# A change to a kernel

A Trainium2 kernel in Tile for eight cores. Each change is traced through the code before it is run; then its result is given, and at the end why.

## The inputs

From the reference program:

~~~python
D_MODEL = 1024
BATCH = 1
SEQ = 1024
DEPTH = 1
N_META = 16
Q_BLOCK = 128
ATT_HEADS = 8
ATT_KV_HEADS = 2
HEAD_DIM = 64
ATT_W = ATT_HEADS * HEAD_DIM
KV_W = ATT_KV_HEADS * HEAD_DIM
IDX_HEADS = 8
IDX_DIM = 64
TOPK_MAX = 256
ROPE_THETA = 10000.0
CONV_W = D_MODEL // 2
CONV_K = 3
D_FF = 256 * ((8 * D_MODEL // 3 + 255) // 256)
LN_EPS = 1e-5
DEEPNORM_ALPHA = (2.0 * DEPTH) ** 0.25
DEEPNORM_BETA = (8.0 * DEPTH) ** -0.25
PROJ_WIDTHS = (ATT_W, KV_W, KV_W, IDX_HEADS * IDX_DIM, IDX_DIM, IDX_HEADS,
               CONV_W, CONV_W, CONV_W, D_MODEL, D_MODEL)
PROJ_W = sum(PROJ_WIDTHS)
kernel_name = "hybrid_dsa_shortconv_macaron_deepnorm"
_drawn_inputs = setup_float32
def setup_float32(seed: int = 0) -> dict:
    key = jax.random.key(0)
    ks = jax.random.split(key, 20)
    f32 = jnp.float32
    def nrm(k, shape, fan_in, scale=1.0):
        return jax.random.normal(k, shape, f32) * (scale * fan_in ** -0.5)
    def gain(k):
        return 1.0 + 0.02 * jax.random.normal(k, (DEPTH, D_MODEL), f32)
    def bias(k):
        return 0.02 * jax.random.normal(k, (DEPTH, D_MODEL), f32)
    beta = DEEPNORM_BETA
    return {
        "x": jax.random.normal(ks[0], (BATCH, SEQ, D_MODEL), f32),
        "meta_tokens": jax.random.normal(ks[1], (N_META, D_MODEL), f32),
        "ffn1_w_gate": nrm(ks[2], (DEPTH, D_MODEL, D_FF), D_MODEL),
        "ffn1_w_up": nrm(ks[3], (DEPTH, D_MODEL, D_FF), D_MODEL),
        "ffn1_w_down": nrm(ks[4], (DEPTH, D_FF, D_MODEL), D_FF, beta),
        "ln1_g": gain(ks[5]),
        "ln1_b": bias(ks[6]),
        "w_in": nrm(ks[7], (DEPTH, D_MODEL, PROJ_W), D_MODEL),
        "conv_w": nrm(ks[8], (DEPTH, CONV_K, CONV_W), CONV_K),
        "w_att_out": nrm(ks[9], (DEPTH, ATT_W, D_MODEL), ATT_W, beta),
        "w_conv_out": nrm(ks[10], (DEPTH, CONV_W, D_MODEL), CONV_W, beta),
        "w_o": nrm(ks[11], (DEPTH, D_MODEL, D_MODEL), D_MODEL, beta),
        "ln2_g": gain(ks[12]),
        "ln2_b": bias(ks[13]),
        "ffn2_w_gate": nrm(ks[14], (DEPTH, D_MODEL, D_FF), D_MODEL),
        "ffn2_w_up": nrm(ks[15], (DEPTH, D_MODEL, D_FF), D_MODEL),
        "ffn2_w_down": nrm(ks[16], (DEPTH, D_FF, D_MODEL), D_FF, beta),
        "ln3_g": gain(ks[17]),
        "ln3_b": bias(ks[18]),
    }
def setup_float32(seed=0):
    import zlib
    import numpy as np
    out = dict(_drawn_inputs(seed))
    spreads = {}
    factors = {'meta_tokens': 6.29,
     'w_att_out': 2.788,
     'ln2_g': 2.864,
     'ln2_b': 2.72,
     'ln3_g': 2.875,
     'ln3_b': 2.903}
    for name, (base, spread) in spreads.items():
        noise = np.random.default_rng([zlib.crc32(name.encode()), seed]).standard_normal(out[name].shape)
        drawn = base * np.exp(spread * noise) if base else spread * noise
        out[name] = __import__('jax').numpy.asarray(drawn.astype(out[name].dtype))
    for name, factor in factors.items():
        out[name] = (out[name] * factor).astype(out[name].dtype)
    return out
def setup_inputs():
    return {k: jnp.asarray(v).astype(jnp.bfloat16) for k, v in setup_float32(0).items()}
~~~

## The kernel

This version passes the check below. Parts that the changes do not touch are left out, as marked.

~~~python
import ml_dtypes
import numpy as np
import concourse.bass as bass
import concourse.tile as tile
from concourse import mybir, dve_ops
from concourse.replica_groups import get_cc_xor_peer_info
A = mybir.AluOpType
AF = mybir.ActivationFunctionType
F32 = mybir.dt.float32
BF16 = mybir.dt.bfloat16
I32 = mybir.dt.int32
X = mybir.AxisListType.X
NM = 16
ALPHA = 2.0 ** 0.25
EPS = 1e-5
FFH = 1408
NEG = -1.0e30
TOPK = 256
CW = 64 + 64 + 4
EXT = 20
EOWN = 18
def input_shard_spec():
    return {
        "ffn1_w_gate": (None, None, "hbm"),
        "ffn1_w_up": (None, None, "hbm"),
        "ffn1_w_down": (None, "hbm", None),
    }
# ... lines 28 to 43 left out
    ident = np.eye(128, dtype=np.float32)
    causal = np.where(np.arange(1024)[None, :] > np.arange(1024)[:, None], NEG, 0.0).astype(ml_dtypes.bfloat16)
    return percore.reshape(8 * 128, CW), meta, ident, causal
def kernel(tc, ins, outs):
    with tc.manual_schedule(engines={mybir.EngineType.PE, mybir.EngineType.Activation, mybir.EngineType.DVE, mybir.EngineType.SP, mybir.EngineType.Pool}):
        _kernel(tc, ins, outs)
def _kernel(tc, ins, outs):
# ... lines 51 to 60 left out
    V, S, P, T = nc.vector, nc.scalar, nc.gpsimd, nc.tensor
# ... lines 62 to 67 left out
    ):
        def big():
            return ps.tile([128, 2, 512], F32, name="b2", tag="b2", bufs=3)
        def small(dt=F32):
            return ps.tile([128, 512 if dt == F32 else 1024], dt, name="b1", tag="b1", bufs=2)
        def warm(n, where=None):
            t = small()[:] if where is None else where()[:, 0, :]
            for _ in range(n):
                T.matmul(t, wz[:, 0:128], wz[:], start=True, stop=True)
        def wslot():
            return wp.tile([128, 4096], BF16, name="w", tag="w")
        wz = cp.tile([128, 512], BF16, name="wz")
        V.memset(wz[:], 0.0)
        warm(7)
        x_own = ap.tile([128, 1024], BF16, name="x_own")
        x_oth = ap.tile([128, 1024], BF16, name="x_oth", tag="scr0")
        x_ext = ap.tile([EXT, 1024], BF16, name="x_ext")
        ident_f = ap.tile([128, 128], F32, name="ident_f")
# ... lines 86 to 95 left out
        def hold(t, trig):
            if trig is not None:
                trig[0](t[0:1, 0:1], trig[1])
        def load_gu(wg, wu, c0, n, trig=None):
            t = wslot()
            hold(t, trig)
            v = t[:, 0:16 * n].rearrange("p (h k f) -> p h k f", h=2, k=8)
            nc.sync.dma_start(out=v[:, 0], in_=wg.rearrange("(k p) f -> p k f", p=128)[:, :, c0:c0 + n])
            nc.sync.dma_start(out=v[:, 1], in_=wu.rearrange("(k p) f -> p k f", p=128)[:, :, c0:c0 + n])
            return v
        def load_rows(w, r0, nr, trig=None):
            t = wslot()
            hold(t, trig)
            v = t[:, 0:nr * 1024].rearrange("p (k f) -> p k f", k=nr)
            nc.sync.dma_start(out=v, in_=w[r0 * 128:(r0 + nr) * 128, :].rearrange("(k p) f -> p k f", p=128))
            return v
        def load_win(c0, n, trig=None):
            t = wslot()
            hold(t, trig)
            v = t[:, 0:8 * n].rearrange("p (k f) -> p k f", k=8)
            nc.sync.dma_start(out=v, in_=w_in[:, :, c0:c0 + n])
            return v
        g1, u1, d1 = ins["ffn1_w_gate"][0], ins["ffn1_w_up"][0], ins["ffn1_w_down"][0]
        f1_gu = [(load_gu(g1, u1, 256 * i, min(256, FFH - 256 * i)), min(256, FFH - 256 * i)) for i in range(6)]
        f1_d = [load_rows(d1, 0, 4), load_rows(d1, 4, 4), load_rows(d1, 8, 3)]
        craw = cp.tile([44, 128], BF16, name="craw")
# ... lines 122 to 124 left out
        percore = cp.tile([128, CW], F32, name="percore")
        nc.sync.dma_start(out=percore[:], in_=percore_d[bass.ds(pid * 128, 128), :])
        metat = cp.tile([16, 128], F32, name="metat")
        nc.sync.dma_start(out=metat[:], in_=meta_d[:, :])
        selA, selB = percore[:, 129:130], percore[:, 130:131]
        rC = percore[:, 0:64]
        rS = percore[:, 64:128]
        w_kv = cp.tile([128, 8, 256], BF16, name="w_kv")
        nc.sync.dma_start(out=w_kv[:], in_=w_in[:, :, 512:768])
        w_ki = cp.tile([128, 8, 72], BF16, name="w_ki")
        nc.sync.dma_start(out=w_ki[:], in_=w_in[:, :, 1280:1352])
        def load_row(name, key):
            t = cp.tile([128, 1024], BF16, name=name, tag=name[0], bufs=2)
            nc.sync.dma_start(out=t[:], in_=ins[key][0:1, :].to_broadcast([128, 1024]))
            return t
        ident = cp.tile([128, 128], BF16, name="ident")
        V.tensor_copy(ident[:], ident_f[:])
        eps4 = cp.tile([128, 1], F32, name="eps4")
        V.memset(eps4[:], 4.0 * EPS)
        dum = cp.tile([128, 1], F32, name="dum")
        S.activation(dum[:], eps4[:], AF.Silu)
        ident4 = cp.tile([128, 4, 128], BF16, name="ident4")
        P.tensor_copy(ident4[:], ident[:].unsqueeze(1).to_broadcast([128, 4, 128]))
        onescol = cp.tile([128, 65], BF16, name="onescol")
        P.memset(onescol[:, 0:64], 0.0)
        P.memset(onescol[:, 64:65], 1.0)
        onesbf = cp.tile([128, 128], BF16, name="onesbf")
        P.memset(onesbf[:], 1.0 / 1024.0)
        pair_rcv = ap.tile([128, 2, 512], BF16, name="pair_rcv")
        pair_rcx = ap.tile([128, 8 * EOWN], BF16, name="pair_rcx")
        kiT = ap.tile([65, 1040], BF16, name="kiT")
        kT = [ap.tile([65, 1040], BF16, name=f"kT{g}") for g in range(2)]
        vall = ap.tile([128, 8, 130], BF16, name="vall")
        P.memset(kT[0][64:65, :], 1.0)
        P.memset(kiT[64:65, :], 0.0)
        qiT = ap.tile([65, 8, 128], BF16, name="qiT")
        P.memset(qiT[64:65, :, :], 0.0)
        P.memset(kT[1][64:65, :], 1.0)
        pair_snd = ap.tile([128, 2, 512], BF16, name="pair_snd", tag="xs")
        pair_snx = ap.tile([128, 8 * EOWN], BF16, name="pair_snx")
        vmsg = ap.tile([128, 2, 65], BF16, name="vmsg")
        P.memset(vmsg[:, :, 64:65], 1.0)
        vmeta = ap.tile([16, 2, 65], BF16, name="vmeta")
        P.memset(vmeta[:, :, 64:65], 1.0)
        ws = ap.tile([128, 32], F32, name="ws")
        for i in range(16):
            P.memset(ws[:, i:i + 1], 2.0 ** -i)
        iota8 = ap.tile([128, 9], F32, name="iota8")
# ... lines 173 to 176 left out
        with tc.collective(replica_groups=groups, shared_outs=shared, sems=7) as cc:
            xT = ap.tile([128, 8, 276], BF16, name="xT", tag="xT")
# ... lines 179 to 189 left out
            hT = ap.tile([128, 11, 276], BF16, name="hT", tag="pt")
            ft = 0
            for (w, n) in f1_gu:
                for j in range(n // 128):
# ... lines 194 to 197 left out
                    sg = ap2.tile([128, 512], BF16, name="sg")
# ... lines 199 to 202 left out
            def wd1(f):
                return f1_d[f // 4][:, f % 4, :]
            def pair_send(dst, src, sem):
                for arm in tc.SwitchCoreId([mybir.EngineType.Pool], n=128):
                    peer = get_cc_xor_peer_info(arm.logical % 128, 1, node_id_4=arm.node_id_4)
                    cc.remote_dma(dst, src, remote_sem=cc.sems[sem], pid=peer.peer_pid, routing_id=peer.peer_routing_id, dma_engine_mask=peer.peer_dma_mask)
                    n = bin(peer.peer_dma_mask).count("1")
                cc.wait_inc(cc.sems[sem], n, acquire=[dst])
# ... lines 211 to 228 left out
            pext = ap.tile([128, 8, EOWN], F32, name="pext")
# ... lines 230 to 232 left out
            ccol = cp.tile([128, 44], F32, name="ccol")
            S.copy(ccol[:], pcc[:, 0:44])
            g1c, b1c, g2c, b2c, cw = (ccol[:, 0:8], ccol[:, 8:16], ccol[:, 16:24], ccol[:, 24:32], ccol[:, 32:44])
            def ln_half(y, st, res, coef, src, h):
                sl = slice(h * 512, (h + 1) * 512)
                V.scalar_tensor_tensor(y[:, sl], res[:, sl], coef, src, op0=A.mult, op1=A.add)
                V.bn_stats(st[:, h, :], y[:, sl])
            def ln_finish(st, tagp):
                mv = ap.tile([128, 2], F32, name=tagp + "mv")
                V.bn_aggr(mv[:], st[:].rearrange("p a b -> p (a b)"))
                sd = ap.tile([128, 1], F32, name=tagp + "sd")
                S.activation(sd[:], mv[:, 1:2], AF.Sqrt, bias=eps4[:])
                rstd = ap.tile([128, 1], F32, name=tagp + "rs")
                V.reciprocal(rstd[:], sd[:])
                return mv[:, 0:1], rstd[:]
# ... lines 248 to 262 left out
            y1 = ap.tile([128, 1024], F32, name="y1", tag="f4b")
            st1 = ap.tile([128, 2, 6], F32, name="st1")
# ... lines 265 to 271 left out
            cpen = ap.tile([128, 1024], BF16, name="cpen", tag="cpen")
# ... lines 273 to 275 left out
            h1T = ap.tile([128, 8, EOWN + 128], BF16, name="h1T")
            ye = ap.tile([128, 8, EOWN], F32, name="ye")
# ... lines 278 to 281 left out
            yeb = ap.tile([128, 8, 2, EOWN], BF16, name="yeb")
# ... lines 283 to 287 left out
            cwd = ap.tile([128, 12, 128], BF16, name="cwd")
            P.tensor_tensor(cwd[:], ident[:].unsqueeze(1).to_broadcast([128, 12, 128]), cw.unsqueeze(2).to_broadcast([128, 12, 128]), op=A.mult)
            stx = ap.tile([128, 2 * EOWN], F32, name="stx")
            S.copy(stx[:], pst[:, 0:2 * EOWN])
            mean_e = stx[:, 0:EOWN]
            var_e = ap.tile([128, EOWN], F32, name="var_e")
# ... lines 294 to 296 left out
            sd_e = ap.tile([128, EOWN], F32, name="sd_e")
            S.activation(sd_e[:], var_e[:], AF.Sqrt, bias=eps4[:])
            rstd_e = ap.tile([128, EOWN], F32, name="rstd_e")
# ... lines 300 to 302 left out
            xn1 = ap.tile([128, 1024], BF16, name="xn1", tag="xn")
# ... lines 304 to 310 left out
            def own(k):
                return h1T[:, k, EOWN:EOWN + 128]
            def gate_mm(pg, w2, q4, js):
                for j in js:
                    for k in range(8):
                        T.matmul(pg[:, j * 128:(j + 1) * 128], w2[q4][:, k, j * 128:(j + 1) * 128], own(k), start=(k == 0), stop=(k == 7))
            def gate_tanh(pg, th, q4):
                S.activation(th[:, q4 * 4:q4 * 4 + 4, :], pg[:].rearrange("p (a b) -> p a b", a=4), AF.Tanh, scale=0.5)
            def gate_half(w2, th, q4):
                pg = small()
                gate_mm(pg, w2, q4, range(4))
                gate_tanh(pg, th, q4)
            pk = big()
            pq = big()
            def proj_k(k):
                T.matmul(pk[:, 0, 0:128], own(k), w_kv[:, k, 0:128], start=(k == 0), stop=False)
                T.matmul(pk[:, 0, 128:200], own(k), w_ki[:, k, :], start=False, stop=(k == 7))
                T.matmul(pk[:, 1, 0:128], own(k), w_kv[:, k, 128:256], start=(k == 0), stop=(k == 7))
            def proj_qi(k):
                T.matmul(pq[:, 0, :], own(k), w_qi[:, k, :], start=(k == 0), stop=(k == 7))
# ... lines 331 to 334 left out
            def rope(E, dst, src, nh, n, C, Sn, nm):
                s3 = src.rearrange("p (h d) -> p h d", h=nh)
                t1 = ap2.tile([128, 4, 64], F32, name=nm + "1", tag="rt1")
                E.tensor_tensor(t1[0:n, 0:nh, :], s3, C.unsqueeze(1).to_broadcast([n, nh, 64]), op=A.mult)
                t2 = ap2.tile([128, 4, 64], F32, name=nm + "2", tag="rt2")
                E.tensor_tensor(t2[0:n, 0:nh, 0:32], s3[:, :, 32:64], Sn[:, 0:32].unsqueeze(1).to_broadcast([n, nh, 32]), op=A.mult)
                E.tensor_tensor(t2[0:n, 0:nh, 32:64], s3[:, :, 0:32], Sn[:, 32:64].unsqueeze(1).to_broadcast([n, nh, 32]), op=A.mult)
                E.tensor_tensor(dst, t1[0:n, 0:nh, :], t2[0:n, 0:nh, :], op=A.add)
            kr = ap.tile([128, 3, 64], BF16, name="kr")
            rope(V, kr[:], pk[:, 0, 0:192], 3, 128, rC, rS, "rt")
            S.copy(vmsg[:, :, 0:64], pk[:, 1, 0:128].rearrange("p (g d) -> p g d", g=2))
            wi = ap.tile([128, 8], BF16, name="wi")
            S.activation(wi[:], pk[:, 0, 192:200], AF.Copy, scale=float(512.0 ** -0.5))
            kmsg = ap.tile([64, 3, 128], BF16, name="kmsg")
            for k in range(4, 8):
                proj_qi(k)
            thv = ap.tile([128, 8, 128], BF16, name="thv", tag="thv")
# ... lines 352 to 356 left out
            V.tensor_copy(kmsg[:, 2, :], tk[0:64, 256:384])
            S.copy(kmsg[:, 0:2, :], tk[0:64, 0:256].rearrange("p (a b) -> p a b", a=2))
            def r8(t):
                return t.rearrange("p (r c) -> p r c", r=8)
            i0 = cc.remote_dma_broadcast_einops(r8(kiT[0:64, 16:1040]), kmsg[:, 2, :], remote_sem=cc.sems[2], repeat="R p f -> S p R f")
            i1 = cc.remote_dma_broadcast_einops(r8(kT[0][0:64, 16:1040]), kmsg[:, 0, :], remote_sem=cc.sems[3], repeat="R p f -> S p R f")
            i2 = cc.remote_dma_broadcast_einops(r8(kT[1][0:64, 16:1040]), kmsg[:, 1, :], remote_sem=cc.sems[4], repeat="R p f -> S p R f")
            i3 = cc.remote_dma_broadcast_einops(vall[:], vmsg[:].rearrange("p g d -> p (g d)"), remote_sem=cc.sems[5], repeat="R p f -> S p R f")
            cc.wait_inc(cc.sems[2], i0, acquire=[kiT[:]])
            cc.wait_inc(cc.sems[3], i1, acquire=[kT[0][:]])
            cc.wait_inc(cc.sems[4], i2, acquire=[kT[1][:]])
            cc.wait_inc(cc.sems[5], i3, acquire=[vall[:]])
            diag = ap.tile([128, 8, 128], BF16, name="diag", tag="diag")
            P.tensor_tensor(diag[:], ident[:].unsqueeze(1).to_broadcast([128, 8, 128]), wi[:].unsqueeze(2).to_broadcast([128, 8, 128]), op=A.mult)
            w_u = load_win(1352, 512, (S.copy, kmsg[0:1, 0, 0:1]))
            w_gc = load_win(2376, 512)
            w_gb = load_win(1864, 512)
            w_co = load_rows(ins["w_conv_out"][0], 0, 4)
            w_ga = [load_win(2888, 512)]
            w_ga.append(load_win(2888 + 512, 512))
            g1r, b1r = load_row("g1r", "ln1_g"), load_row("b1r", "ln1_b")
            g2r, b2r = load_row("g2r", "ln2_g"), load_row("b2r", "ln2_b")
            qir = ap.tile([128, 8, 64], BF16, name="qir")
            for q4 in range(2):
                rope(V, qir[:, q4 * 4:q4 * 4 + 4, :], pq[:, 0, q4 * 256:(q4 + 1) * 256], 4, 128, rC, rS, "rt")
            pm = big()[:, 0, :]
            for (c0, c1, w) in ((0, 128, w_kv[:, :, 0:128]), (128, 192, w_ki[:, :, 0:64]), (192, 320, w_kv[:, :, 128:256])):
                for k in range(8):
                    T.matmul(pm[0:16, c0:c1], h1T[:, k, 0:16], w[:, k, :], start=(k == 0), stop=(k == 7))
            pms = ap.tile([16, 192], F32, name="pms")
            S.copy(pms[:], pm[0:16, 0:192])
            S.copy(vmeta[:, :, 0:64], pm[0:16, 192:320].rearrange("p (g d) -> p g d", g=2))
            km = ap.tile([16, 3, 64], BF16, name="km")
            rope(P, km[:], pms[:], 3, 16, metat[:, 0:64], metat[:, 64:128], "pt")
            gate_mm(pg, w_gv, 0, (1, 2))
            def qi_T(q4, copy):
                tq = small(BF16)
                for j in range(4):
                    T.transpose(tq[0:64, j * 128:(j + 1) * 128], qir[:, q4 * 4 + j, :], ident[:])
                copy(qiT[0:64, q4 * 4:q4 * 4 + 4, :], tq[0:64, 0:512].rearrange("p (h t) -> p h t", h=4))
            qi_T(0, V.tensor_copy)
            gate_mm(pg, w_gv, 0, (3,))
            qi_T(1, S.copy)
            gate_tanh(pg, thv, 0)
            S.activation(thv[:, 0:4, :], thv[:, 0:4, :], AF.Copy, bias=1.0)
            warm(1, big)
            sc = ap.tile([128, 1040], F32, name="sc", tag="f4b")
            mx = ap.tile([128, 8], F32, name="mx")
            psc = {}
            rls = {}
            def score_logits(c, hp):
                pi = big()
                for e in range(2):
                    T.matmul(pi[:, e, :], qiT[:, 2 * hp + e, :], kiT[:, 16 + c * 512:16 + (c + 1) * 512], start=True, stop=True)
                rl = ap2.tile([128, 2, 512], BF16, name="rl", tag="rl", bufs=3)
                if hp % 2:
                    V.tensor_scalar(rl[:], pi[:], 0.0, None, op0=A.max)
                else:
                    S.activation(rl[:], pi[:], AF.Relu)
                rls[c, hp] = rl
            def score_acc(c, hp):
                if hp == 0:
                    psc[c] = small()
                for e in range(2):
                    h = 2 * hp + e
                    T.matmul(psc[c][:], diag[:, h, :], rls[c, hp][:, e, :], start=(h == 0), stop=(h == 7))
            def half_stats(c):
                V.custom_op(dve_ops.TENSOR_TENSOR_REDUCE_ADD_MAX, out=sc[:, 16 + c * 512:16 + (c + 1) * 512], in0=psc[c][:], in1=cpen[:, c * 512:(c + 1) * 512], s0=-3.0e38, s1=1.0, accum_out=mx[:, c:c + 1])
                V.tensor_reduce(mx[:, 4 + c:5 + c], psc[c][:], axis=X, op=A.min)
            seq = [(c, hp) for c in range(2) for hp in range(4)]
            for i in range(3):
                score_logits(*seq[i])
            for i, (c, hp) in enumerate(seq):
# ... lines 430 to 434 left out
                if i == 4:
                    tkm = big()[:].bitcast(BF16)[:, 0, :]
                    for j in range(3):
                        T.transpose(tkm[0:64, j * 16:(j + 1) * 16], km[:, j, :], ident[0:16, 0:16])
                    S.copy(kiT[0:64, 0:16], tkm[0:64, 32:48])
                    S.copy(kT[0][0:64, 0:16], tkm[0:64, 0:16])
                    S.copy(kT[1][0:64, 0:16], tkm[0:64, 16:32])
                if i == 5:
                    pimm = big()
                    for h in range(8):
                        T.matmul(pimm[:, 0, h * 16:(h + 1) * 16], qiT[:, h, :], kiT[:, 0:16], start=True, stop=True)
                    rm = ap.tile([128, 128], BF16, name="rm")
                    S.activation(rm[:], pimm[:, 0, 0:128], AF.Relu)
            for h in range(8):
                T.matmul(pimm[:, 1, 0:16], diag[:, h, :], rm[:, h * 16:(h + 1) * 16], start=(h == 0), stop=(h == 7))
# ... lines 450 to 453 left out
            hi = ap.tile([128, 1], F32, name="hi")
            lo = ap.tile([128, 1], F32, name="lo")
            V.reduce_max(hi[:], mx[:, 0:3], axis=X)
            V.tensor_reduce(lo[:], mx[:, 4:7], axis=X, op=A.min)
            wd = ap.tile([128, 1], F32, name="wd")
# ... lines 459 to 461 left out
            xs = ap.tile([128, 1040], BF16, name="xs", tag="xs")
            junk = ap.tile([128, 1040], BF16, name="junk")
            cnt = ap.tile([128, 1], F32, name="cnt")
            dd = ap.tile([128, 1], F32, name="dd")
            tt = ap.tile([128, 1], F32, name="tt")
            steps = ap.tile([128, 32], F32, name="steps")
# ... lines 468 to 470 left out
            def bisect(first, last):
                for i in range(first, last + 1):
                    V.tensor_scalar(junk[:], xs[:], tt[:], 0.0, op0=A.is_ge, op1=A.add, accum_out=cnt[:])
                    V.tensor_scalar(dd[:], cnt[:], float(TOPK) - 0.5, -0.5, op0=A.is_ge, op1=A.add)
                    V.scalar_tensor_tensor(tt[:], dd[:], steps[:, i:i + 1], tt[:], op0=A.mult, op1=A.add)
            bisect(1, 8)
            cen = ap.tile([128, 1], F32, name="cen")
            V.tensor_tensor(cen[:], lo[:], tt[:], op=A.add)
            V.tensor_scalar(xs[:], sc[:], cen[:], None, op0=A.subtract)
            V.memset(tt[:], 0.0)
            bisect(8, 11)
            top = ap.tile([128, 9], F32, name="top")
            ub = ap.tile([128, 1], F32, name="ub")
            V.scalar_tensor_tensor(ub[:], steps[:, 12:13], 1.0, tt[:], op0=A.mult, op1=A.add)
            V.tensor_scalar(junk[:], xs[:], ub[:], 0.0, op0=A.is_ge, op1=A.add, accum_out=cnt[:])
            lb = ap.tile([128, 1], F32, name="lb")
            V.scalar_tensor_tensor(lb[:], steps[:, 12:13], -1.0625, tt[:], op0=A.mult, op1=A.add)
            V.tensor_tensor(lb[:], lb[:], cen[:], op=A.add)
            zz = ap.tile([128, 1040], F32, name="zz", tag="f4a")
            V.scalar_tensor_tensor(zz[:], junk[:], NEG, sc[:], op0=A.mult, op1=A.add)
            rk = ap.tile([128, 1], F32, name="rk")
            V.tensor_scalar(rk[:], cnt[:], -1.0, float(TOPK), op0=A.mult, op1=A.add)
            V.tensor_scalar(rk[:], rk[:], 9.0, None, op0=A.min)
            V.max(out=top[:, 0:8], in_=zz[:])
            V.tensor_copy(top[:, 8:9], lb[:])
            pick = ap.tile([128, 9], F32, name="pick")
            thr = ap.tile([128, 1], F32, name="thr")
            V.scalar_tensor_tensor(pick[:], iota8[:], rk[:], top[:], op0=A.is_equal, op1=A.mult, accum_out=thr[:])
            V.tensor_tensor(thr[:], thr[:], lb[:], op=A.max)
            pen = ap.tile([128, 1040], BF16, name="pen", tag="cpen")
            V.tensor_scalar(pen[:], sc[:], thr[:], NEG, op0=A.is_lt, op1=A.mult)
            pq = small()
            for k in range(8):
                T.matmul(pq[:], own(k), w_q[:, k, :], start=(k == 0), stop=(k == 7))
            qs = ap.tile([128, 512], F32, name="qs", tag="scr0")
            S.copy(qs[:], pq[:])
            uc = ap.tile([128, 4, 132], BF16, name="uc")
            gb = ap.tile([128, 4, 128], BF16, name="gb")
            for c in range(4):
                puc = big()
                cs = slice(c * 128, (c + 1) * 128)
                for k in range(8):
                    T.matmul(puc[:, 0, 0:132], w_u[:, k, cs], h1T[:, k, 14:146], start=(k == 0), stop=(k == 7))
# ... lines 514 to 517 left out
                uS = ap2.tile([128, 132], F32, name="uS")
                S.copy(uS[:], puc[:, 0, 0:132])
                cS = ap2.tile([128, 132], F32, name="cS")
                S.copy(cS[:], puc[:, 1, 0:132])
                P.tensor_tensor(uc[:, c, :], uS[:], cS[:], op=A.mult)
                S.copy(gb[:, c, :], puc[:, 0, 256:384])
            gate_half(w_gv, thv, 1)
            S.activation(thv[:, 4:8, :], thv[:, 4:8, :], AF.Copy, bias=1.0)
            w_ao = load_rows(ins["w_att_out"][0], 0, 4)
            w_oo = [load_rows(ins["w_o"][0], 0, 4), load_rows(ins["w_o"][0], 4, 4)]
            g2, u2, d2 = ins["ffn2_w_gate"][0], ins["ffn2_w_up"][0], ins["ffn2_w_down"][0]
            lg = wslot()[:].rearrange("p (h c) -> p h c", h=4)
            f2_gu = [load_gu(g2, u2, 256 * i, 256) for i in range(2)]
            halo = ap.tile([128, 4, 2], F32, name="halo")
            P.tensor_scalar(halo[:], uc[:, :, 0:2], selA, None, op0=A.mult)
            halo2 = ap.tile([128, 4, 2], F32, name="halo2")
            P.tensor_scalar(halo2[:], uc[:, :, 2:4], selB, None, op0=A.mult)
            P.tensor_tensor(uc[:, :, 2:4], halo[:], halo2[:], op=A.add)
            cv = ap.tile([128, 4, 128], BF16, name="cv")
            pcv = small()
            for c in range(4):
                for j in range(3):
                    T.matmul(pcv[:, c * 128:(c + 1) * 128], cwd[:, 4 * j + c, :], uc[:, c, 2 + j:130 + j], start=(j == 0), stop=(j == 2))
            cvs = ap2.tile([128, 4, 128], F32, name="cvs", tag="rl", bufs=3)
            S.copy(cvs[:], pcv[:].rearrange("p (a b) -> p a b", a=4))
            P.tensor_tensor(cv[:], cvs[:], gb[:], op=A.mult)
            qr = ap.tile([128, 8, 64], BF16, name="qr")
            for q4 in range(2):
                rope(P, qr[:, q4 * 4:q4 * 4 + 4, :], qs[:, q4 * 256:(q4 + 1) * 256], 4, 128, rC, rS, "pt")
            tha = ap.tile([128, 8, 128], BF16, name="tha", tag="tha")
            gate_half(w_ga, tha, 0)
            yc = ap.tile([128, 8, 128], BF16, name="yc", tag="yc")
            for q4 in range(2):
                py = small()
                for j in range(4):
                    d = q4 * 4 + j
                    for k in range(4):
                        T.matmul(py[:, j * 128:(j + 1) * 128], w_co[:, k, d * 128:(d + 1) * 128], cv[:, k, :], start=(k == 0), stop=(k == 3))
                S.copy(yc[:, q4 * 4:q4 * 4 + 4, :], py[:].rearrange("p (a b) -> p a b", a=4))
            gate_half(w_ga, tha, 1)
            S.activation(dum[:], eps4[:], AF.Exp)
            qT = [ap.tile([65, 4, 128], BF16, name=f"qT{g}") for g in range(2)]
            tq = small(BF16)
            for h in range(8):
                T.transpose(tq[0:64, h * 128:(h + 1) * 128], qr[:, h, :], ident[:])
            for g in range(2):
                S.copy(qT[g][0:64, :, :], tq[0:64, g * 512:(g + 1) * 512].rearrange("p (h t) -> p h t", h=4))
            P.tensor_tensor(thv[:], thv[:], yc[:], op=A.mult)
            pcs = ap.tile([128, 2, 512], F32, name="pcs", tag="xT")
            def conv_out(h):
                pc = small()
                for k in range(8):
                    T.matmul(pc[:], thv[:, k, :], w_oo[k // 4][:, k % 4, h * 512:(h + 1) * 512], start=(k == 0), stop=(k == 7))
                S.copy(pcs[:, h, :], pc[:])
            g3r, b3r = load_row("g3r", "ln3_g"), load_row("b3r", "ln3_b")
            f2_gu += [load_gu(g2, u2, 256 * i, 256) for i in range(2, 5)]
            plm = small()
            for h in range(8):
                T.matmul(plm[:, h * 16:(h + 1) * 16], qT[h // 4][0:64, h % 4, :], kT[h // 4][0:64, 0:16], start=True, stop=True)
            lm = ap.tile([128, 8, 16], F32, name="lm")
            mm = ap.tile([128, 2, 8], F32, name="mm")
            PT = ap.tile([128, 9, 1024], BF16, name="PT", tag="pt")
            attn = ap.tile([128, 8, 64], BF16, name="attn")
            mneg = ap.tile([128, 8], F32, name="mneg")
            pls = {}
            def L(h):
                g, j = h // 4, h % 4
                pl = big()
                for c in range(2):
                    T.matmul(pl[:, c, :], qT[g][0:64, j, :], kT[g][0:64, 16 + c * 512:16 + (c + 1) * 512], start=True, stop=True)
                if g:
                    S.copy(lg[:, j, :], pl[:].rearrange("p a b -> p (a b)"))
                    pls[h] = lg[:, j, :]
                else:
                    pls[h] = pl[:].rearrange("p a b -> p (a b)")
            def rowmax(h):
                V.custom_op(dve_ops.TENSOR_TENSOR_REDUCE_ADD_MAX, out=junk[:, 0:1024], in0=pls[h], in1=pen[:, 16:1040], s0=-3.0e38, s1=1.0, accum_out=mm[:, 1, h:h + 1])
            def diagmax(p):
                hs = slice(2 * p, 2 * p + 2)
                V.tensor_tensor(mneg[:, hs], mm[:, 0, hs], mm[:, 1, hs], op=A.max)
                md = ap2.tile([128, 2, 128], BF16, name="md")
                V.scalar_tensor_tensor(md[:], ident4[:, 0:2, :], -1.0, mneg[:, hs].unsqueeze(2).to_broadcast([128, 2, 128]), op0=A.mult, op1=A.mult)
                return md
            def putmax(p, md):
                g, j = p // 2, 2 * (p % 2)
                pmr = small()
                T.matmul(pmr[0:65, 0:256], onescol[:], md[:].rearrange("p a b -> p (a b)"), start=True, stop=True)
                S.copy(qT[g][64:65, j:j + 2, :], pmr[64:65, 0:256].rearrange("p (a b) -> p a b", a=2))
            def E(p, q):
                g, j = p // 2, 2 * (p % 2)
                qv = qT[g][:, j:j + 2, :].rearrange("p a b -> p (a b)")
                iv = ident4[:, 0:2, :].rearrange("p a b -> p (a b)")
                cols = slice(p * 256, (p + 1) * 256)
                if q == 2:
                    pm_ = small()
                    T.matmul(pm_[0:16, :], kT[g][:, 0:16], qT[g][:].rearrange("p a b -> p (a b)"), start=True, stop=False)
                    T.matmul(pm_[0:16, :], pen[:, 0:16], ident4[:].rearrange("p a b -> p (a b)"), start=False, stop=True)
                    S.activation(PT[0:16, 8, g * 512:(g + 1) * 512], pm_[0:16, :], AF.Exp, scale=0.125)
                    return
                pl = big()
                for e in range(4):
                    c0 = 16 + (4 * q + e) * 128
                    o_ = pl[:, e // 2, (e % 2) * 256:(e % 2) * 256 + 256]
                    T.matmul(o_, kT[g][:, c0:c0 + 128], qv, start=True, stop=False)
                    T.matmul(o_, pen[:, c0:c0 + 128], iv, start=False, stop=True)
                S.activation(PT[:, 4 * q:4 * q + 4, cols], pl[:].rearrange("p a (b c) -> p (a b) c", b=2), AF.Exp, scale=0.125)
            pas = {}
            def PV(p):
                g = p // 2
                if p % 2 == 0:
                    pas[g] = small()
                pav = pas[g][:, 0:260].rearrange("p (h d) -> p h d", h=4)
                for h in (2 * p, 2 * p + 1):
                    for t in range(9):
                        m = 128 if t < 8 else 16
                        vv = vall[:, t, g * 65:(g + 1) * 65] if t < 8 else vmeta[:, g, :]
                        T.matmul(pav[:, h % 4, :], PT[0:m, t, h * 128:(h + 1) * 128], vv, start=(t == 0), stop=(t == 8))
            def PVout(g):
                pav = pas[g][:, 0:260].rearrange("p (h d) -> p h d", h=4)
                rc = ap2.tile([128, 4, 1], F32, name="rc")
                V.reciprocal(rc[:], pav[:, :, 64:65])
                V.tensor_tensor(attn[:, g * 4:g * 4 + 4, :], pav[:, :, 0:64], rc[:].to_broadcast([128, 4, 64]), op=A.mult)
            attT = ap.tile([128, 4, 128], BF16, name="attT")
            def att_T(g):
                ta = small(BF16)
                for c in range(2):
                    T.transpose(ta[:, c * 128:(c + 1) * 128], attn[:, 4 * g + 2 * c:4 * g + 2 * c + 2, :], ident[:])
                V.tensor_copy(attT[:, 2 * g:2 * g + 2, :], ta[:, 0:256].rearrange("p (a b) -> p a b", a=2))
            def att_out(g):
                for q4 in range(2):
                    for j in range(4):
                        d = q4 * 4 + j
                        for k in (2 * g, 2 * g + 1):
                            T.matmul(py[q4][:, 0, j * 128:(j + 1) * 128], w_ao[:, k, d * 128:(d + 1) * 128], attT[:, k, :], start=(k == 0 and j == 0), stop=(k == 3 and j == 3))
            L(4), L(5), L(6)
            conv_out(0)
            L(7), L(0)
            conv_out(1)
            L(1), L(2)
            V.tensor_tensor(lm[:], plm[:, 0:128].rearrange("p (h m) -> p h m", h=8), pen[:, 0:16].unsqueeze(1).to_broadcast([128, 8, 16]), op=A.add)
            V.tensor_reduce(mm[:, 0, :], lm[:], axis=X, op=A.max)
            h1 = ap.tile([128, 1024], F32, name="h1", tag="h1")
            P.tensor_tensor(h1[:], xn1[:], g1r[:], op=A.mult)
            P.tensor_tensor(h1[:], h1[:], b1r[:], op=A.add)
            P.tensor_scalar(h1[:], h1[:], 2.0 * ALPHA, None, op0=A.mult)
            P.tensor_tensor(h1[:], h1[:], pcs[:].rearrange("p a b -> p (a b)"), op=A.add)
            mds = []
            for p in range(4):
                rowmax(2 * p)
                if p == 0:
                    L(3)
                rowmax(2 * p + 1)
                mds.append(diagmax(p))
            warm(6)
            putmax(0, mds[0])
            E(0, 0)
            putmax(1, mds[1])
            E(0, 1)
            E(0, 2), E(1, 0)
            putmax(2, mds[2])
            E(1, 1)
            PV(0)
            E(2, 0)
            putmax(3, mds[3])
            E(2, 1)
            PV(1)
            PVout(0)
            E(3, 0)
            E(2, 2)
            att_T(0)
            E(3, 1)
            S.activation(dum[:], eps4[:], AF.Sqrt)
            PV(2)
            warm(1)
            PV(3)
            PVout(1)
            py = [big(), big()]
            att_out(0)
            att_T(1)
            att_out(1)
            f2_gu.append(load_gu(g2, u2, 256 * 5, 256))
            mg = ap.tile([128, 8, 128], BF16, name="mg", tag="yc")
            for (d0, d1) in ((0, 2), (2, 4), (4, 8)):
                q4, e = d0 // 4, d0 % 4
                V.scalar_tensor_tensor(mg[:, d0:d1, :], tha[:, d0:d1, :], 1.0, py[q4][:, 0, e * 128:(e + d1 - d0) * 128].rearrange("p (a b) -> p a b", b=128), op0=A.add, op1=A.mult)
            po = [big(), big()]
            for (h, ks) in ((0, range(4)), (1, range(4)), (0, range(4, 8)), (1, range(4, 8))):
                for k in ks:
                    T.matmul(po[h][:, 0, :], mg[:, k, :], w_oo[k // 4][:, k % 4, h * 512:(h + 1) * 512], start=(k == 0), stop=(k == 7))
            y2 = ap.tile([128, 1024], F32, name="y2", tag="f4b")
            st2 = ap.tile([128, 2, 6], F32, name="st2")
            for h in range(2):
                ln_half(y2, st2, h1, 1.0, po[h][:, 0, :], h)
            mu2, rstd2 = ln_finish(st2, "l2")
            warm(12)
            S.activation(dum[:], eps4[:], AF.Silu)
            xn2 = ap.tile([128, 1024], BF16, name="xn2", tag="xn")
            h2T = ap.tile([128, 8, 128], BF16, name="h2T", tag="tha")
            normalise_T(y2, mu2, rstd2, lambda d: h2T[:, d, :], xn2, g2c, b2c)
            h2 = ap.tile([128, 1024], F32, name="h2", tag="h1")
            P.tensor_tensor(h2[:], xn2[:], g2r[:], op=A.mult)
            P.tensor_tensor(h2[:], h2[:], b2r[:], op=A.add)
        every = ap.tile([128, 8, 1024], BF16, name="every", tag="pt")
        with tc.collective(replica_groups=groups, shared_outs=[every[:]], sems=4) as cc:
            hT2 = ap.tile([128, 22, 128], BF16, name="hT2", tag="hT2")
            f2_d = []
            for i in range(11):
                w = f2_gu[i]
                pgu = big()
                for h in range(2):
                    for j in range(2):
                        for k in range(8):
                            T.matmul(pgu[:, h, j * 128:(j + 1) * 128], w[:, h, k, j * 128:(j + 1) * 128], h2T[:, k, :], start=(k == 0), stop=(k == 7))
                sg = ap2.tile([128, 512], BF16, name="sg")
                S.activation(sg[:, 0:256], pgu[:, 0, 0:256], AF.Silu)
                V.tensor_tensor(hT2[:, 2 * i:2 * i + 2, :], sg[:, 0:256].rearrange("p (a b) -> p a b", a=2), pgu[:, 1, 0:256].rearrange("p (a b) -> p a b", a=2), op=A.mult)
                while len(f2_gu) + len(f2_d) < min(17, 9 + i + 1):
                    if len(f2_gu) < 11:
                        f2_gu.append(load_gu(g2, u2, 256 * len(f2_gu), 256))
                    else:
                        f2_d.append(load_rows(d2, 4 * len(f2_d), min(4, 22 - 4 * len(f2_d))))
            S.activation(dum[:], eps4[:], AF.Sqrt)
            y3 = ap.tile([128, 1024], F32, name="y3", tag="f4b")
            st3 = ap.tile([128, 4, 6], F32, name="st3")
            for (c0, n) in ((0, 512), (512, 256), (768, 256)):
                dst = big()[:, 0, 0:n]
                for f in range(22):
                    T.matmul(dst, hT2[:, f, :], f2_d[f // 4][:, f % 4, c0:c0 + n], start=(f == 0), stop=(f == 21))
                V.scalar_tensor_tensor(y3[:, c0:c0 + n], h2[:, c0:c0 + n], 2.0 * ALPHA, dst, op0=A.mult, op1=A.add)
                for c in range(c0, c0 + n, 256):
                    V.bn_stats(st3[:, c // 256, :], y3[:, c:c + 256])
            mu3, rstd3 = ln_finish(st3, "l3")
            nmr = ap.tile([128, 1], F32, name="nmr")
            V.scalar_tensor_tensor(nmr[:], mu3, -1.0, rstd3, op0=A.mult, op1=A.mult)
            o = ap.tile([128, 1024], BF16, name="o", tag="yc")
            xn3 = ap.tile([128, 3, 256], BF16, name="xn3")
            def send(c):
                sl = slice(c * 256, (c + 1) * 256)
                for arm in tc.SwitchCoreId([mybir.EngineType.Pool], n=128):
                    r = arm.logical % 8
                    if r:
                        peer = get_cc_xor_peer_info(arm.logical % 128, r, node_id_4=arm.node_id_4)
                        cc.remote_dma(every[:, r, sl], o[:, sl], remote_sem=cc.sems[c], pid=peer.peer_pid, routing_id=peer.peer_routing_id, dma_engine_mask=peer.peer_dma_mask)
                    elif c == 0:
                        cc.wait_entry_barrier(synchronizes=[every[:]])
# ... lines 763 to 783 left out
~~~

## The check

Each version is built for the chip and then run in the instruction-level simulator with its race detector on. The run must end, and the outputs must be finite and agree with the reference within bounds. A version can fail by a data race, a semaphore race, a deadlock, NaN or inf, wrong values, a read of memory that it has not written, or a refusal by the build. The simulator fills memory that was never written with NaN and refuses most reads of bytes that still belong to an earlier tile. Tile gives a tile its slot at its first write; tiles of one tag take their slots in the order in which the code first writes them, while other ready work may be reordered; a deadlock over slots is found when the kernel is built. The race detector takes semaphore waits and drains, with what follows from them, as order. Queue order serves between TensorE's matmuls and transposes, except in the row-tile case below; on another engine it does not order a compute instruction's write after an earlier compute instruction's read, whatever the distance. It also counts as data races, when nothing orders them, two engines on one PSUM bank and 32-partition quadrant, reads included; two matmuls from different row tiles of one tiling mode into one bank and quadrant; and two Pool instructions in which different Q7 cores both read or both write the same 16 partitions, the cores being counted from each operand's start partition. A wait on an engine's compute instruction covers its earlier compute instructions. Most reads of SBUF or PSUM bytes last written under another tensor's name are refused, padding included.

## Change 1, to the kernel above

~~~diff
--- before.py
+++ after.py
@@ -400,6 +400,11 @@
             gate_tanh(pg, thv, 0)
             S.activation(thv[:, 0:4, :], thv[:, 0:4, :], AF.Copy, bias=1.0)
             warm(1, big)
+            qT = [ap.tile([65, 4, 128], BF16, name=f"qT{g}") for g in range(2)]
+            for g in range(2):
+                P.memset(qT[g][64:65, :, :], 0.0)
+            top_b = ap.tile([128, 1], F32, name="top_b")
+            P.memset(top_b[:], 1.0e25)
             sc = ap.tile([128, 1040], F32, name="sc", tag="f4b")
             mx = ap.tile([128, 8], F32, name="mx")
             psc = {}
@@ -504,9 +509,12 @@
                 T.matmul(pq[:], own(k), w_q[:, k, :], start=(k == 0), stop=(k == 7))
             qs = ap.tile([128, 512], F32, name="qs", tag="scr0")
             S.copy(qs[:], pq[:])
+            qr = ap.tile([128, 8, 64], BF16, name="qr")
             uc = ap.tile([128, 4, 132], BF16, name="uc")
             gb = ap.tile([128, 4, 128], BF16, name="gb")
             for c in range(4):
+                if c % 2 == 0:
+                    rope(P, qr[:, c * 2:c * 2 + 4, :], qs[:, c * 128:(c + 2) * 128], 4, 128, rC, rS, "pt")
                 puc = big()
                 cs = slice(c * 128, (c + 1) * 128)
                 for k in range(8):
@@ -541,11 +549,30 @@
             cvs = ap2.tile([128, 4, 128], F32, name="cvs", tag="rl", bufs=3)
             S.copy(cvs[:], pcv[:].rearrange("p (a b) -> p a b", a=4))
             P.tensor_tensor(cv[:], cvs[:], gb[:], op=A.mult)
-            qr = ap.tile([128, 8, 64], BF16, name="qr")
-            for q4 in range(2):
-                rope(P, qr[:, q4 * 4:q4 * 4 + 4, :], qs[:, q4 * 256:(q4 + 1) * 256], 4, 128, rC, rS, "pt")
             tha = ap.tile([128, 8, 128], BF16, name="tha", tag="tha")
+            tq = small(BF16)
+            for h in range(8):
+                T.transpose(tq[0:64, h * 128:(h + 1) * 128], qr[:, h, :], ident[:])
+            for g in range(2):
+                S.copy(qT[g][0:64, :, :], tq[0:64, g * 512:(g + 1) * 512].rearrange("p (h t) -> p h t", h=4))
             gate_half(w_ga, tha, 0)
+            pls = {}
+            def L(h):
+                g, j = h // 4, h % 4
+                pl = big()
+                for c in range(2):
+                    T.matmul(pl[:, c, :], qT[g][:, j, :], kT[g][:, 16 + c * 512:16 + (c + 1) * 512], start=True, stop=True)
+                if g:
+                    pls[h] = lg[:, j, :]
+                elif h == 0:
+                    pls[h] = ap.tile([128, 1024], BF16, name="lg0", tag="diag")[:]
+                elif h < 3:
+                    pls[h] = ap2.tile([128, 1024], BF16, name="lg1", tag="rl", bufs=3)[:]
+                else:
+                    pls[h] = mk[:, 1, :]
+                S.copy(pls[h], pl[:].rearrange("p a b -> p (a b)"))
+            L(4)
+            L(5)
             yc = ap.tile([128, 8, 128], BF16, name="yc", tag="yc")
             for q4 in range(2):
                 py = small()
@@ -554,54 +581,40 @@
                     for k in range(4):
                         T.matmul(py[:, j * 128:(j + 1) * 128], w_co[:, k, d * 128:(d + 1) * 128], cv[:, k, :], start=(k == 0), stop=(k == 3))
                 S.copy(yc[:, q4 * 4:q4 * 4 + 4, :], py[:].rearrange("p (a b) -> p a b", a=4))
+            L(6)
             gate_half(w_ga, tha, 1)
+            L(7)
+            plm = small()
+            for h in range(8):
+                T.matmul(plm[:, h * 16:(h + 1) * 16], qT[h // 4][:, h % 4, :], kT[h // 4][:, 0:16], start=True, stop=True)
             S.activation(dum[:], eps4[:], AF.Exp)
-            qT = [ap.tile([65, 4, 128], BF16, name=f"qT{g}") for g in range(2)]
-            tq = small(BF16)
-            for h in range(8):
-                T.transpose(tq[0:64, h * 128:(h + 1) * 128], qr[:, h, :], ident[:])
-            for g in range(2):
-                S.copy(qT[g][0:64, :, :], tq[0:64, g * 512:(g + 1) * 512].rearrange("p (h t) -> p h t", h=4))
             P.tensor_tensor(thv[:], thv[:], yc[:], op=A.mult)
             pcs = ap.tile([128, 2, 512], F32, name="pcs", tag="xT")
             def conv_out(h):
-                pc = small()
+                pc = big()[:, 0, :] if h else small()[:]
                 for k in range(8):
-                    T.matmul(pc[:], thv[:, k, :], w_oo[k // 4][:, k % 4, h * 512:(h + 1) * 512], start=(k == 0), stop=(k == 7))
-                S.copy(pcs[:, h, :], pc[:])
+                    T.matmul(pc, thv[:, k, :], w_oo[k // 4][:, k % 4, h * 512:(h + 1) * 512], start=(k == 0), stop=(k == 7))
+                S.copy(pcs[:, h, :], pc)
             g3r, b3r = load_row("g3r", "ln3_g"), load_row("b3r", "ln3_b")
             f2_gu += [load_gu(g2, u2, 256 * i, 256) for i in range(2, 5)]
-            plm = small()
-            for h in range(8):
-                T.matmul(plm[:, h * 16:(h + 1) * 16], qT[h // 4][0:64, h % 4, :], kT[h // 4][0:64, 0:16], start=True, stop=True)
             lm = ap.tile([128, 8, 16], F32, name="lm")
             mm = ap.tile([128, 2, 8], F32, name="mm")
             PT = ap.tile([128, 9, 1024], BF16, name="PT", tag="pt")
             attn = ap.tile([128, 8, 64], BF16, name="attn")
             mneg = ap.tile([128, 8], F32, name="mneg")
-            pls = {}
-            def L(h):
-                g, j = h // 4, h % 4
-                pl = big()
-                for c in range(2):
-                    T.matmul(pl[:, c, :], qT[g][0:64, j, :], kT[g][0:64, 16 + c * 512:16 + (c + 1) * 512], start=True, stop=True)
-                if g:
-                    S.copy(lg[:, j, :], pl[:].rearrange("p a b -> p (a b)"))
-                    pls[h] = lg[:, j, :]
-                else:
-                    pls[h] = pl[:].rearrange("p a b -> p (a b)")
             def rowmax(h):
                 V.custom_op(dve_ops.TENSOR_TENSOR_REDUCE_ADD_MAX, out=junk[:, 0:1024], in0=pls[h], in1=pen[:, 16:1040], s0=-3.0e38, s1=1.0, accum_out=mm[:, 1, h:h + 1])
             def diagmax(p):
                 hs = slice(2 * p, 2 * p + 2)
                 V.tensor_tensor(mneg[:, hs], mm[:, 0, hs], mm[:, 1, hs], op=A.max)
-                md = ap2.tile([128, 2, 128], BF16, name="md")
-                V.scalar_tensor_tensor(md[:], ident4[:, 0:2, :], -1.0, mneg[:, hs].unsqueeze(2).to_broadcast([128, 2, 128]), op0=A.mult, op1=A.mult)
+                md = ap.tile([128, 2, 128], BF16, name=f"md{p}")
+                for e in range(2):
+                    V.tensor_scalar(md[:, e, :], ident[:], mneg[:, 2 * p + e:2 * p + e + 1], -1.0, op0=A.mult, op1=A.mult)
                 return md
-            def putmax(p, md):
+            def putmax(p):
                 g, j = p // 2, 2 * (p % 2)
-                pmr = small()
-                T.matmul(pmr[0:65, 0:256], onescol[:], md[:].rearrange("p a b -> p (a b)"), start=True, stop=True)
+                pmr = misc
+                T.matmul(pmr[0:65, 0:256], onescol[:], mds[p][:].rearrange("p a b -> p (a b)"), start=True, stop=True)
                 S.copy(qT[g][64:65, j:j + 2, :], pmr[64:65, 0:256].rearrange("p (a b) -> p a b", a=2))
             def E(p, q):
                 g, j = p // 2, 2 * (p % 2)
@@ -609,7 +622,7 @@
                 iv = ident4[:, 0:2, :].rearrange("p a b -> p (a b)")
                 cols = slice(p * 256, (p + 1) * 256)
                 if q == 2:
-                    pm_ = small()
+                    pm_ = misc
                     T.matmul(pm_[0:16, :], kT[g][:, 0:16], qT[g][:].rearrange("p a b -> p (a b)"), start=True, stop=False)
                     T.matmul(pm_[0:16, :], pen[:, 0:16], ident4[:].rearrange("p a b -> p (a b)"), start=False, stop=True)
                     S.activation(PT[0:16, 8, g * 512:(g + 1) * 512], pm_[0:16, :], AF.Exp, scale=0.125)
@@ -618,14 +631,13 @@
                 for e in range(4):
                     c0 = 16 + (4 * q + e) * 128
                     o_ = pl[:, e // 2, (e % 2) * 256:(e % 2) * 256 + 256]
-                    T.matmul(o_, kT[g][:, c0:c0 + 128], qv, start=True, stop=False)
-                    T.matmul(o_, pen[:, c0:c0 + 128], iv, start=False, stop=True)
+                    T.matmul(o_, kT[g][:, c0:c0 + 128], qv, start=True, stop=(g == 0))
+                    if g:
+                        T.matmul(o_, pen[:, c0:c0 + 128], iv, start=False, stop=True)
                 S.activation(PT[:, 4 * q:4 * q + 4, cols], pl[:].rearrange("p a (b c) -> p (a b) c", b=2), AF.Exp, scale=0.125)
             pas = {}
             def PV(p):
                 g = p // 2
-                if p % 2 == 0:
-                    pas[g] = small()
                 pav = pas[g][:, 0:260].rearrange("p (h d) -> p h d", h=4)
                 for h in (2 * p, 2 * p + 1):
                     for t in range(9):
@@ -648,58 +660,62 @@
                     for j in range(4):
                         d = q4 * 4 + j
                         for k in (2 * g, 2 * g + 1):
-                            T.matmul(py[q4][:, 0, j * 128:(j + 1) * 128], w_ao[:, k, d * 128:(d + 1) * 128], attT[:, k, :], start=(k == 0 and j == 0), stop=(k == 3 and j == 3))
-            L(4), L(5), L(6)
+                            T.matmul(py[:, q4, j * 128:(j + 1) * 128], w_ao[:, k, d * 128:(d + 1) * 128], attT[:, k, :], start=(k == 2 and j == 0), stop=(k == 1 and j == 3))
+            mk = ap.tile([128, 2, 1024], BF16, name="mk", tag="f4a")
+            L(0), L(1)
             conv_out(0)
-            L(7), L(0)
-            conv_out(1)
-            L(1), L(2)
+            L(2), L(3)
+            tm = small(BF16)
+            for t in range(8):
+                T.transpose(tm[:, t * 128:(t + 1) * 128], pen[:, 16 + t * 128:144 + t * 128], ident[:])
+            S.activation(mk[:, 0, :], tm[:], AF.Relu, bias=top_b[:])
             V.tensor_tensor(lm[:], plm[:, 0:128].rearrange("p (h m) -> p h m", h=8), pen[:, 0:16].unsqueeze(1).to_broadcast([128, 8, 16]), op=A.add)
             V.tensor_reduce(mm[:, 0, :], lm[:], axis=X, op=A.max)
             h1 = ap.tile([128, 1024], F32, name="h1", tag="h1")
             P.tensor_tensor(h1[:], xn1[:], g1r[:], op=A.mult)
             P.tensor_tensor(h1[:], h1[:], b1r[:], op=A.add)
             P.tensor_scalar(h1[:], h1[:], 2.0 * ALPHA, None, op0=A.mult)
+            mds = {}
+            def masked(p):
+                for q in range(2):
+                    pt = PT[:, 4 * q:4 * q + 4, p * 256:(p + 1) * 256].rearrange("p t (h q) -> p t h q", h=2)
+                    mv = mk[:, 0, q * 512:(q + 1) * 512].rearrange("p (t q) -> p t q", t=4).unsqueeze(2).to_broadcast([128, 4, 2, 128])
+                    V.tensor_tensor(pt, pt, mv, op=A.min)
+            for p in (2, 3, 0, 1):
+                rowmax(2 * p)
+                rowmax(2 * p + 1)
+                mds[p] = diagmax(p)
+            misc = small()
+            pas[1] = small()
+            putmax(2)
+            E(2, 0), E(2, 1)
+            putmax(3)
+            E(3, 0), E(3, 1), E(3, 2)
+            PV(2)
+            conv_out(1)
             P.tensor_tensor(h1[:], h1[:], pcs[:].rearrange("p a b -> p (a b)"), op=A.add)
-            mds = []
-            for p in range(4):
-                rowmax(2 * p)
-                if p == 0:
-                    L(3)
-                rowmax(2 * p + 1)
-                mds.append(diagmax(p))
-            warm(6)
-            putmax(0, mds[0])
-            E(0, 0)
-            putmax(1, mds[1])
-            E(0, 1)
-            E(0, 2), E(1, 0)
-            putmax(2, mds[2])
-            E(1, 1)
-            PV(0)
-            E(2, 0)
-            putmax(3, mds[3])
-            E(2, 1)
-            PV(1)
+            putmax(0)
+            E(0, 0), E(0, 1)
+            PV(3)
+            masked(0)
+            PVout(1)
+            putmax(1)
+            E(1, 0), E(1, 1), E(1, 2)
+            S.activation(dum[:], eps4[:], AF.Sqrt)
+            masked(1)
+            att_T(1)
+            py = big()
+            att_out(1)
+            pas[0] = small()
+            PV(0), PV(1)
             PVout(0)
-            E(3, 0)
-            E(2, 2)
             att_T(0)
-            E(3, 1)
-            S.activation(dum[:], eps4[:], AF.Sqrt)
-            PV(2)
-            warm(1)
-            PV(3)
-            PVout(1)
-            py = [big(), big()]
             att_out(0)
-            att_T(1)
-            att_out(1)
             f2_gu.append(load_gu(g2, u2, 256 * 5, 256))
             mg = ap.tile([128, 8, 128], BF16, name="mg", tag="yc")
             for (d0, d1) in ((0, 2), (2, 4), (4, 8)):
                 q4, e = d0 // 4, d0 % 4
-                V.scalar_tensor_tensor(mg[:, d0:d1, :], tha[:, d0:d1, :], 1.0, py[q4][:, 0, e * 128:(e + d1 - d0) * 128].rearrange("p (a b) -> p a b", b=128), op0=A.add, op1=A.mult)
+                V.scalar_tensor_tensor(mg[:, d0:d1, :], tha[:, d0:d1, :], 1.0, py[:, q4, e * 128:(e + d1 - d0) * 128].rearrange("p (a b) -> p a b", b=128), op0=A.add, op1=A.mult)
             po = [big(), big()]
             for (h, ks) in ((0, range(4)), (1, range(4)), (0, range(4, 8)), (1, range(4, 8))):
                 for k in ks:
~~~

### Trace

1. Hunks in order.
 - h1: `qT` allocated earlier, row 64 zeroed on Pool; new `top_b` = 1.0e25.
 - h2: `qr` and its two Pool ropes move into the `uc` loop.
 - h3: `tq`/`qT` transposes move up; `L` now uses all 65 rows and copies every head to SBUF: `lg`, tag `diag`, tag `rl`, `mk[:, 1]`. `L(4)`, `L(5)` are issued early.
 - h4, h5: `L(6)`, `L(7)`, `plm` move; `conv_out(1)` takes a `b2` tile; `md` becomes four `ap` tiles; `putmax` and E(.,2) share `misc`.
 - h6: E drops `pen` for g == 0; PV takes `pas` from outside.
 - h7: `py` is one two-bank tile; `mk`, `tm`, `masked`; heads 4-7 run first; `mg` reads `py[:, q4]`.

2. Rope indices. `qr[:, c * 2:c * 2 + 4, :]` with `qs[:, c * 128:(c + 2) * 128]`: c=0 gives heads 0-3 and columns 0-255; c=2 gives heads 4-7 and 256-511. The rope reads SBUF only, so Pool is legal. `qs` is written by `S.copy(qs[:], pq[:])` just above.

3. Are all 65 rows of `qT` written before `L(4)`? Rows 0-63 come from the two S.copy of `tq`, row 64 from `P.memset(qT[g][64:65, :, :], 0.0)`, all under the same names. `kT[g]` row 64 is 1.0 for both g. The extra term is 0 x 1 = 0, so the logits and `plm` are unchanged. `putmax` overwrites row 64 later; `plm` and all eight L calls precede the first `putmax` in code, and that write-after-read is on tracked tiles.

4. Slots of `w`. Does `lg`, now first written before f2_gu 2-4, starve the pool? The initial nine loads and `9 + i + 1` suggest nine slots (the pool line is left out). At L(4) the tiles still needed are w_co, w_ga[1], w_ao, w_oo x2, f2_gu 0 and 1: seven. w_ga[0] has just been read, so `lg` is at worst ninth. Then f2_gu 2, 3, 4 take the slots of w_ga[0], w_co and w_ga[1], whose matmuls all precede those loads in code. f2_gu[5] needs a ninth release: `lg` (last read `rowmax(7)`) or w_ao, both earlier in code. No cycle.

5. Tags of the copied logits. `lg0` is 2048 B per partition, as `diag` is; the last reader of `diag` is the `pimm[:, 1]` matmul, long before. `lg1` is 2048 B, like `rl` and `cvs`; three slots, two held, the last until `rowmax(2)`. `mk` is 4096 B in `f4a`, where `zz` was 4160 B. Its first write is L(3)'s S.copy, which waits for `V.max(..., in_=zz[:])`. Could that stall ACT in a cycle? VectorE from bisect to `pen` waits on no ACT instruction after L(0), so ACT is released.

6. PSUM `b1`, two slots, first writes: pg, `plm`, `pc` of conv_out(0), `tm`, `misc`, `pas[1]`. `plm` stays until `lm`, which needs `pen`. `pc` follows pg in the other slot, freed by the pcs copy; `tm` takes it; `tm` needs `pen`, available from VectorE. `misc` and `pas[1]` then take the slots freed by `lm` and by the Relu into `mk[:, 0]`. While both are held (PV(2) to E(1,2)), is a third `b1` requested? `conv_out(1)` uses `big()[:, 0, :]`, E(.,0) and E(.,1) use `big()`. None. `att_T(1)` follows E(1,2), the last user of `misc`, so its `ta` has a slot; `pas[0]` comes after that, when `pas[1]` has been read by PVout(1). `att_T(0)` takes whichever is free. No deadlock.

7. `misc` reuse. putmax(2) writes rows 0-64 and ACT reads row 64; putmax(3) likewise; E(3,2) writes rows 0-15 x 512 and ACT reads them; then putmax(0), putmax(1), E(1,2). Each group begins with `start=True`. The Trainium skill's PSUM page says a first matmul clears written-bits over its bank and the quadrants it writes, so stale bits do not matter. K is 65 or 128, both the full row tile; TensorE versus ACT on one tile is ordered as tracked accesses.

8. `tm`: eight transposes of `pen[:, 16 + t*128 : 144 + t*128]`; t=0 gives 16:144, t=7 gives 912:1040, within 1040. Output is bf16, 1024 columns, one bank. Relu(-1e30 + 1e25) = 0; Relu(0 + 1e25) = 1e25, finite in bf16. `top_b` is memset on all 128 partitions.

9. `masked`. `PT[:, 4q:4q+4, p*256:(p+1)*256]` becomes [128,4,2,128]: key block, head, query. `mk` becomes [128,4,1,128] broadcast over heads; partition is the key in both. min gives 0 for masked keys and the probability elsewhere. Is the pattern legal? Each operand has three free dimensions, the broadcast one with step 0; the Trainium skill's VectorE operand page gives tensor_tensor three 3-D patterns. If that count included the partition dimension it would fail, but its SBUF page lists step/num pairs apart from the channel count. Both inputs are in SBUF from partition 0, the same quadrant.

10. Can the unmasked exponential overflow for g == 0? The shift is the maximum over allowed keys. Weights scaled by fan-in on normalised rows give q and k near unit spread, so 0.125 x logit has spread near 1. Excluded keys exceed the shift by perhaps 10, far from 88. Even an infinity would be clipped by min to 1e25 or 0, though it might be reported on the way; it is not expected. The bf16 rounding of logits in `rowmax` moves only the shift, which the softmax ratio cancels.

11. `md`. Each of four `ap` tiles has its own name, like `kT0`/`kT1`, so all live at once. `V.tensor_scalar(..., mneg column, -1.0)` has one fp32 pointer and one immediate: legal, and equal to ident x mneg x -1. Space grows by roughly 1-2 KiB net; the total cannot be formed from the printed lines.

12. Completeness of PT. PV(2), PV(3) follow E(2,0), E(2,1), E(3,0), E(3,1), E(3,2). PV(0), PV(1) follow E(0,.), E(1,.), E(1,2), masked(0), masked(1). Meta rows for g=0 come from E(1,2), which keeps `pen` and runs after putmax(0) and putmax(1). The order holds.

13. `att_out`: group 1 first, `start=(k == 2 and j == 0)` once per bank `py[:, q4]`. j=0 k=2 clears and writes, k=3 adds; j=1 k=2 finds clear bits and overwrites; j=3 ends alike. att_out(0) adds k=0,1 and `stop` falls on k==1, j==3. Nothing else uses those banks between. `attT[:, 2:4]` is written by att_T(1), `attT[:, 0:2]` by att_T(0), each before its use. `py` plus `po` need three `b2` tiles, exactly the count.

14. Removed lines: `warm(6)` and `warm(1)` carry no data. The `pcs` add into `h1` still comes after conv_out(1), so both halves are written first. `thv` times `yc` still precedes both conv_out calls.

15. No fault is established. The riskiest new access is the in-place broadcast min on PT, closed by the three free dimensions and matching key/query layout of step 9; the residual risks are the space total and an unseen tag user. The forecast is a pass.

Verdict before the run: it passes the check (chance of passing: 77 in 100).

### Result

The version passed the check.

## Why change 1 passed

A near version deadlocked:

~~~text
concourse.bass_interp.DeadlockException: Deadlock detected!
Tile b1_1994 (needed by I-1995, InstMatmult from kernel.py::596) is waiting for a slot of tag 'b1' (without tag= or offset=, a tile's tag is its name) of pool 'ps' (bufs=2); all of that tag's slots are held by b1_1927, b1_1928.
Tile w_2259 (needed by I-2260, InstDMACopy from kernel.py::103) is waiting for a slot of tag 'w' (without tag= or offset=, a tile's tag is its name) of pool 'wp' (bufs=9); all of that tag's slots are held by w_1658, w_1660, w_1662, w_1665, w_1668, w_1842, w_1845, w_1848, w_2143.
If the tiles on a line above must be live at the same time, raise bufs= for their tag or give some of them another tag.
[cut]
~~~

From that version to this one:

~~~diff
--- before.py
+++ after.py
@@ -592,8 +592,8 @@
             pcs = ap.tile([128, 2, 512], F32, name="pcs", tag="xT")
             def conv_out(h):
-                pc = small()
+                pc = big()[:, 0, :] if h else small()[:]
                 for k in range(8):
-                    T.matmul(pc[:], thv[:, k, :], w_oo[k // 4][:, k % 4, h * 512:(h + 1) * 512], start=(k == 0), stop=(k == 7))
-                S.copy(pcs[:, h, :], pc[:])
+                    T.matmul(pc, thv[:, k, :], w_oo[k // 4][:, k % 4, h * 512:(h + 1) * 512], start=(k == 0), stop=(k == 7))
+                S.copy(pcs[:, h, :], pc)
             g3r, b3r = load_row("g3r", "ln3_g"), load_row("b3r", "ln3_b")
             f2_gu += [load_gu(g2, u2, 256 * i, 256) for i in range(2, 5)]
~~~

The place most likely to break was the pair of `b1` slots (`bufs=2`) while two long-lived tiles hold both: `misc = small()` and `pas[1] = small()`. `misc` is last used by `E(1, 2)`, `pas[1]` by `PVout(1)`. Between them stands `conv_out(1)`, placed after `PV(2)`. In this version it takes `pc = big()[:, 0, :] if h else small()[:]`, so h = 1 draws on tag `b2` (three slots), whose tiles there are each released by one activation or copy. The other tiles in that stretch, from `E(..., 0)` and `E(..., 1)`, also use `big()`. The next `small()` is in `att_T(1)`, after the last use of both.

The near version had `pc = small()`. Its message says a `b1` tile needed by the InstMatmult of line 596 waits while `b1_1927, b1_1928` hold all slots. By the line numbers of the diff, line 596 is the matmul in `conv_out`. The two holders have consecutive numbers, as fits `misc` and `pas[1]`, the only two `small()` calls made one right after the other, so the waiting tile is `pc` of `conv_out(1)`. `misc` is written again by `putmax(0)`, `putmax(1)` and `E(1, 2)`, and `pas[1]` by `PV(3)`. All these matmuls come after it in the code, and `tc.manual_schedule` lists PE, so they do not run ahead of it and no slot frees. The `w` line is likely a follow-on: all nine slots held, among them `w_oo`, which that matmul reads. The rule comes from the message and the code order of the matmuls.

The trace in hindsight. The forecast was right, and step 6 decided it: "is a third `b1` requested?", closed by `big()[:, 0, :]`, which the near version's deadlock confirms. Its bracket "PV(2) to E(1,2)" runs too far: `pas[1]` is last used by `PVout(1)`, and from there to `E(1, 2)` only `misc` is held, which does not change the answer.

Step 10 is loose: "0.125 x logit has spread near 1" is an estimate from the input scales; no printed line bounds it. The pass settles overflow for these inputs only.

Step 4 guessed nine `w` slots; the message's `bufs=9` confirms it. Step 11 left the space total open; the build settles it. Step 9's pattern doubt is settled for build and simulator; a chip was not run.

Step 13 holds: `py` and two `po` tiles make three `b2` slots.

To carry over. When a change makes two tiles of a two-slot tag long-lived under a `tc.manual_schedule` that lists PE, list every other tile of that tag, including those inside helper functions, that a matmul first writes while both slots are held and both holders still have later matmuls; give each another tag, raise `bufs=`, or place it after the last use of one holder.
